# A change to a kernel

A Trainium2 kernel in Tile. Each change is traced through the code before it is run; then its result is given, and at the end why.

## The reference

~~~python
import numpy as np
def setup_inputs():
    batch, heads, seq, dim = 8, 8, 512, 64
    return {
        "q": np.random.randn(batch, heads, seq, dim).astype(np.float32),
        "k": np.random.randn(batch, heads, seq, dim).astype(np.float32),
    }
def reference(q: np.ndarray, k: np.ndarray) -> np.ndarray:
    scale = 1.0 / np.sqrt(q.shape[-1])
    return (np.einsum('bhqd,bhkd->bhqk', q, k) * scale).astype(np.float32)
import numpy as _np_drawn
_drawn = setup_inputs
def setup_inputs():
    _np_drawn.random.seed(56809997)
    return _drawn()
~~~

## The kernel

This version passes the check below.

~~~python
import concourse.bass as bass
import concourse.tile as tile
from concourse import bass_utils, mybir
def kernel_body(
    tc: tile.TileContext,
    q: bass.AP,
    k: bass.AP,
    out: bass.AP,
):
    nc = tc.nc
    B, H, S, D = q.shape
    scale = 1.0 / (D ** 0.5)
    P = 128
    Q = 32
    UNITS = B // 2
    G = H // 2
    M = P // (2 * H)
    R = S // M
    J = R // 2
    RO = 8
    U = S // RO
    JJ = J // RO
    PAIRS = RO
    ALL = 2 * B
    f32 = mybir.dt.float32
    bf16 = mybir.dt.bfloat16
    mult = mybir.AluOpType.mult
    names = ["ready", "zeroed", "pe", "next0", "next1", "act0", "act1", "dve0", "dve1"]
    sem = {name: nc.alloc_semaphore(name) for name in names}
    load_sems = [nc.alloc_semaphore(f"load{n}") for n in range(2 * UNITS)]
    parts = [load_sems[0]] + [nc.alloc_semaphore(f"load0_{n}") for n in range(1, 4)]
    store_sems = [nc.alloc_semaphore(f"store{n}") for n in range(3)]
    q_r = q.rearrange("(v b) (x s h) (m j) d -> v (s h m) (b x) (j d)", b=2, x=2, s=2, j=R)
    k_r = k.rearrange("(v b) (x s h) (m j) d -> v (s h m) (b x) (j d)", b=2, x=2, s=2, j=R)
    out_r = out.rearrange("(v b) (x s h) (u i) k -> v s b (h u) x (i k)", b=2, x=2, s=2, i=RO)
    bigs = [nc.alloc_sbuf_tensor(f"big{n}", [P, 2, RO, S], f32)[:] for n in range(3)]
    xb = nc.alloc_sbuf_tensor("xb", [P, 2 * UNITS, J, D, 2], bf16)[:]
    kT = nc.alloc_sbuf_tensor("kT", [P, 2 * G, S], bf16)[:]
    qz = nc.alloc_sbuf_tensor("qz", [P, 2 * G, RO, P], bf16)[:]
    pss = [nc.alloc_psum_tensor(f"ps{n}", [P, 2, S], f32)[:] for n in range(4)]
    xw = xb.rearrange("p n w d e -> p n (w d e)").bitcast(f32).rearrange(
        "p n (w d) -> p n w d", d=D)
    kw = kT.bitcast(f32)
    qw = qz.bitcast(f32)
    def xf(v):
        return bigs[(0, 1, 2, 1)[v]].rearrange("p x i k -> p (x i k)").rearrange(
            "p (x s c) -> p x s c", x=2, s=2)
    def store_buffer(g):
        return bigs[(0, 2, 1)[g % 3]]
    def rows(v, x):
        return (k_r, q_r)[x][v]
    def load(v, x):
        nc.sync.dma_start(out=xf(v)[:, x].rearrange("p s c -> p (s c)"), in_=rows(v, x)
                          ).then_inc(load_sems[2 * v + x], 16)
    def load_part(queue, n):
        dst = xf(0)[:, 0].rearrange("p s c -> p (s c)")[n:P:4]
        return queue.dma_start(out=dst, in_=rows(0, 0)[:, n]).then_inc(parts[n], 16)
    for n, queue in enumerate((nc.sync, nc.scalar)):
        tc.no_tile_sem_insts.add(load_part(queue, n).ins.name)
    tc.close()
    tc.compile()
    takers = ["act", "dve", "act", "act", "dve", "act", "dve", "act"]
    share = {who: takers.count(who) for who in ("act", "dve")}
    taken = [takers[:p + 1].count(takers[p]) for p in range(PAIRS)]
    for n in (2, 3):
        load_part(nc.sync, n)
    for n in range(1, 2 * (UNITS - 1)):
        load(n // 2, n % 2)
    nc.sync.sem_inc(sem["next0"], 1)
    for x in range(2):
        nc.sync.wait_ge(sem["ready"], 3 + x)
        load(UNITS - 1, x)
    for g in range(ALL):
        for who in ("act", "dve"):
            nc.sync.wait_ge(sem[f"{who}{g // 2 % 2}"], share[who] * (g % 2 + 1))
        nc.sync.dma_start(out=out_r[g // 4, g // 2 % 2, g % 2],
                          in_=store_buffer(g).rearrange("p x i k -> p x (i k)")
                          ).then_inc(store_sems[g % 3], 16)
        for later in ((1, 2) if g == 0 else (g + 2,)):
            if later < ALL:
                if later < 3:
                    nc.sync.wait_ge(sem["ready"], 4 + 2 * later)
                else:
                    nc.sync.wait_ge(store_sems[later % 3], later // 3 * 16)
                nc.sync.sem_inc(sem[f"next{later // 2 % 2}"], 1)
    for n in range(3):
        nc.sync.wait_ge(store_sems[n], 16 * len(range(n, ALL, 3)))
    for v in range(UNITS):
        for x in range(2):
            for part in [load_sems[2 * v + x]] if v or x else parts:
                nc.gpsimd.wait_ge(part, 16)
            for s in range(2):
                src = xf(v)[:, x, s]
                dst = xb[:, 2 * v + x]
                if x == 0:
                    src = src.rearrange("p (w e d) -> p w e d", e=2, d=D)
                    dst = dst[:, s * J // 2:(s + 1) * J // 2].rearrange("p w d e -> p w e d")
                else:
                    src = src.rearrange("p (jj e i d) -> p jj e i d", e=2, i=RO, d=D)
                    dst = dst.rearrange("p (i jj) d e -> p jj e i d", i=RO)[
                        :, s * JJ // 2:(s + 1) * JJ // 2]
                cast = nc.gpsimd.tensor_copy(out=dst, in_=src)
            cast.then_inc(sem["ready"], 1)
    pe = nc.tensor
    pe.wait_ge(sem["zeroed"], 2)
    with pe.Fori(0, ALL // 4):
        for t in range(4):
            two, r = divmod(t, 2)
            off = {1: ("act", 2 * share["act"]), 2: ("dve", 2 * share["dve"]), 3: ("next", 2)}
            for p in range(PAIRS):
                n, i = t * 2 + p // 4, p % 4 * 2
                ahead = (p + 4) % PAIRS
                of = t if p >= 4 else (t + 3) % 4
                for w in range(2):
                    if w == 0:
                        who = takers[ahead]
                        pe.wait_ge(sem[f"{who}{of // 2}"], of % 2 * share[who] + taken[ahead])
                    elif p == 0:
                        pe.wait_ge(sem[f"next{two}"], r + 1)
                    ins = pe.matmul(out=pss[p % 4][:, w, :], lhsT=qz[:, n, i + w], rhs=kT[:, n],
                                    start=True, stop=True)
                    if w == 0 and r == 1 and p in off:
                        ins.then_inc(sem[f"{off[p][0]}{1 - two}"], -off[p][1])
                ins.then_inc(sem["pe"], 1)
    def turn_keys(b, y):
        s = b % 2 * 2 * Q
        return nc.vector.transpose(
            out=kw[2 * y * Q:2 * (y + 1) * Q, b % 2 * G:(b % 2 + 1) * G].rearrange(
                "d g (m w) -> d w m g", w=J),
            in_=xw[s:s + 2 * Q, b // 2 * 2, :, y * Q:(y + 1) * Q])
    def turn_queries(b, y, h):
        s = (b % 2 * 2 + h) * Q
        d = (2 * y + h) * Q
        return nc.vector.transpose(
            out=qw[d:d + Q, b % 2 * G:(b % 2 + 1) * G, :, h * Q:(h + 1) * Q].rearrange(
                "d g i (m jj) -> d i jj m g", jj=JJ),
            in_=xw[s:s + Q, b // 2 * 2 + 1, :, y * Q:(y + 1) * Q].rearrange(
                "p (i jj) d -> p i jj d", i=RO))
    def steps(b):
        nc.vector.wait_ge(sem["ready"], b // 2 * 2 + 1)
        yield turn_keys(b, 0)
        yield turn_keys(b, 1)
        nc.vector.wait_ge(sem["ready"], b // 2 * 2 + 2)
        for y in range(2):
            for h in range(2):
                yield turn_queries(b, y, h)
    nc.vector.memset(qz, 0.0).then_inc(sem["zeroed"], 1)
    nc.vector.wait_ge(sem["zeroed"], 1)
    given = [("act1", 2 * share["act"]), ("dve1", 2 * share["dve"]), ("next1", 2)]
    for n, last in enumerate(steps(0)):
        if n < len(given):
            last.then_inc(sem[given[n][0]], given[n][1])
    last.then_inc(sem["zeroed"], 1)
    after = {(0, 1): 1, (0, 4): 1, (0, 6): 2, (1, 1): 2}
    coming = iter(())
    for pair in range(ALL * PAIRS):
        g, p = divmod(pair, PAIRS)
        o = store_buffer(g)[:, p // 4, p % 4 * 2:p % 4 * 2 + 2, :]
        ps = pss[pair % 4]
        if takers[p] == "act":
            nc.scalar.wait_ge(sem["pe"], pair + 1)
            freed = nc.scalar.mul(out=o, in_=ps, mul=scale)
        else:
            nc.vector.wait_ge(sem["pe"], pair + 1)
            freed = nc.vector.tensor_scalar(out=o, in0=ps, scalar1=scale, scalar2=None, op0=mult)
        freed.then_inc(sem[f"{takers[p]}{g // 2 % 2}"], 1)
        if p == 0 and g % 2 == 0 and g // 2 + 1 < 2 * UNITS:
            coming = steps(g // 2 + 1)
        for _ in range(after.get((g % 2, p), 0)):
            next(coming, None)
_INS = ['q', 'k']
_OUTS = [((8, 8, 512, 512), 'float32')]
def kernel(**inputs):
    import numpy as _np
    import concourse.bacc as _bacc
    import concourse.tile as _tile
    from concourse import mybir as _mybir
    from concourse.bass_utils import run_bass_kernel_spmd as _run
    nc = _bacc.Bacc("TRN2", target_bir_lowering=False, num_devices=1)
    arrays, args = {}, []
    for name in _INS:
        a = _np.ascontiguousarray(inputs[name])
        if a.dtype.kind in "iu":
            a = a.astype(_np.int64)
        arrays[f"in_{name}_dram"] = a
        args.append(nc.dram_tensor(f"in_{name}_dram", a.shape, _mybir.dt.from_np(a.dtype), kind="ExternalInput").ap())
    for i, (shape, dtype) in enumerate(_OUTS):
        dt = _mybir.dt.from_np(_np.dtype(dtype))
        args.append(nc.dram_tensor(f"out_{i}_dram", shape, dt, kind="ExternalOutput").ap())
    with _tile.TileContext(nc) as tc:
        kernel_body(tc, *args)
    r = _run(nc, [arrays], core_ids=[0])
    got = tuple(r.results[0][f"out_{i}_dram"] for i in range(len(_OUTS)))
    return got[0]
~~~

## The check

Each version is built for the chip and then run in the instruction-level simulator with its race detector on. The run must end, and the outputs must be finite and agree with the reference within bounds. A version can fail by a data race, a semaphore race, a deadlock, NaN or inf, wrong values, a read of memory that it has not written, or a refusal by the build. The simulator fills memory that was never written with NaN and refuses most reads of bytes that still belong to an earlier tile. Tile gives a tile its slot at its first write; tiles of one tag take their slots in the order in which the code first writes them, while other ready work may be reordered; a deadlock over slots is found when the kernel is built. The race detector takes semaphore waits and drains, with what follows from them, as order. Queue order serves between TensorE's matmuls and transposes, except in the row-tile case below; on another engine it does not order a compute instruction's write after an earlier compute instruction's read, whatever the distance. It also counts as data races, when nothing orders them, two engines on one PSUM bank and 32-partition quadrant, reads included; two matmuls from different row tiles of one tiling mode into one bank and quadrant; and two Pool instructions in which different Q7 cores both read or both write the same 16 partitions, the cores being counted from each operand's start partition. A wait on an engine's compute instruction covers its earlier compute instructions. Most reads of SBUF or PSUM bytes last written under another tensor's name are refused, padding included.

## Change 1, to the kernel above

~~~diff
--- before.py
+++ after.py
@@ -28,16 +28,15 @@
     names = ["ready", "zeroed", "pe", "next0", "next1", "act0", "act1", "dve0", "dve1"]
     sem = {name: nc.alloc_semaphore(name) for name in names}
     load_sems = [nc.alloc_semaphore(f"load{n}") for n in range(2 * UNITS)]
-    parts = [load_sems[0]] + [nc.alloc_semaphore(f"load0_{n}") for n in range(1, 4)]
+    halves = [load_sems[0], nc.alloc_semaphore("load0b")]
     store_sems = [nc.alloc_semaphore(f"store{n}") for n in range(3)]
-    q_r = q.rearrange("(v b) (x s h) (m j) d -> v (s h m) (b x) (j d)", b=2, x=2, s=2, j=R)
-    k_r = k.rearrange("(v b) (x s h) (m j) d -> v (s h m) (b x) (j d)", b=2, x=2, s=2, j=R)
+    out_0 = out.rearrange("b (h t x) (u i) k -> b t x h u (i k)", h=2, x=2, i=RO)
     out_r = out.rearrange("(v b) (x s h) (u i) k -> v s b (h u) x (i k)", b=2, x=2, s=2, i=RO)
     bigs = [nc.alloc_sbuf_tensor(f"big{n}", [P, 2, RO, S], f32)[:] for n in range(3)]
     xb = nc.alloc_sbuf_tensor("xb", [P, 2 * UNITS, J, D, 2], bf16)[:]
     kT = nc.alloc_sbuf_tensor("kT", [P, 2 * G, S], bf16)[:]
     qz = nc.alloc_sbuf_tensor("qz", [P, 2 * G, RO, P], bf16)[:]
-    pss = [nc.alloc_psum_tensor(f"ps{n}", [P, 2, S], f32)[:] for n in range(4)]
+    ps = nc.alloc_psum_tensor("ps", [P, RO, S], f32)[:]
     xw = xb.rearrange("p n w d e -> p n (w d e)").bitcast(f32).rearrange(
         "p n (w d) -> p n w d", d=D)
     kw = kT.bitcast(f32)
@@ -48,22 +47,24 @@
     def store_buffer(g):
         return bigs[(0, 2, 1)[g % 3]]
     def rows(v, x):
-        return (k_r, q_r)[x][v]
+        if v == 0:
+            return (k, q)[x][:2].rearrange("b g (m j) d -> (b g m) (j d)", j=R)
+        return (k, q)[x].rearrange(
+            "(v b) (x s h) (m j) d -> v (s h m) (b x) (j d)", b=2, x=2, s=2, j=R)[v]
     def load(v, x):
         nc.sync.dma_start(out=xf(v)[:, x].rearrange("p s c -> p (s c)"), in_=rows(v, x)
                           ).then_inc(load_sems[2 * v + x], 16)
-    def load_part(queue, n):
-        dst = xf(0)[:, 0].rearrange("p s c -> p (s c)")[n:P:4]
-        return queue.dma_start(out=dst, in_=rows(0, 0)[:, n]).then_inc(parts[n], 16)
-    for n, queue in enumerate((nc.sync, nc.scalar)):
-        tc.no_tile_sem_insts.add(load_part(queue, n).ins.name)
+    for s, queue in enumerate((nc.sync, nc.scalar)):
+        first_load = queue.dma_start(
+            out=xf(0)[:, 0, s], in_=rows(0, 0)[:, s * R * D // 2:(s + 1) * R * D // 2]
+        ).then_inc(halves[s], 16)
+        tc.no_tile_sem_insts.add(first_load.ins.name)
     tc.close()
     tc.compile()
-    takers = ["act", "dve", "act", "act", "dve", "act", "dve", "act"]
-    share = {who: takers.count(who) for who in ("act", "dve")}
-    taken = [takers[:p + 1].count(takers[p]) for p in range(PAIRS)]
-    for n in (2, 3):
-        load_part(nc.sync, n)
+    groups = [(0, 2, "dve"), (2, 3, "act"), (5, 3, "act")]
+    share = {"act": 4, "dve": 2}
+    def stored(n, tiles):
+        return sum(32 if g < 4 else 16 for g in range(n, tiles, 3))
     for n in range(1, 2 * (UNITS - 1)):
         load(n // 2, n % 2)
     nc.sync.sem_inc(sem["next0"], 1)
@@ -73,23 +74,30 @@
     for g in range(ALL):
         for who in ("act", "dve"):
             nc.sync.wait_ge(sem[f"{who}{g // 2 % 2}"], share[who] * (g % 2 + 1))
-        nc.sync.dma_start(out=out_r[g // 4, g // 2 % 2, g % 2],
-                          in_=store_buffer(g).rearrange("p x i k -> p x (i k)")
-                          ).then_inc(store_sems[g % 3], 16)
+        o = store_buffer(g).rearrange("p x i k -> p x (i k)")
+        if g < 4:
+            for x in range(2):
+                nc.sync.dma_start(out=out_0[g // 2, g % 2, x], in_=o[:, x]
+                                  ).then_inc(store_sems[g % 3], 16)
+        else:
+            nc.sync.dma_start(out=out_r[g // 4, g // 2 % 2, g % 2], in_=o
+                              ).then_inc(store_sems[g % 3], 16)
         for later in ((1, 2) if g == 0 else (g + 2,)):
             if later < ALL:
                 if later < 3:
                     nc.sync.wait_ge(sem["ready"], 4 + 2 * later)
                 else:
-                    nc.sync.wait_ge(store_sems[later % 3], later // 3 * 16)
+                    nc.sync.wait_ge(store_sems[later % 3], stored(later % 3, later))
                 nc.sync.sem_inc(sem[f"next{later // 2 % 2}"], 1)
     for n in range(3):
-        nc.sync.wait_ge(store_sems[n], 16 * len(range(n, ALL, 3)))
+        nc.sync.wait_ge(store_sems[n], stored(n, ALL))
     for v in range(UNITS):
         for x in range(2):
-            for part in [load_sems[2 * v + x]] if v or x else parts:
-                nc.gpsimd.wait_ge(part, 16)
+            if v or x:
+                nc.gpsimd.wait_ge(load_sems[2 * v + x], 16)
             for s in range(2):
+                if v == x == 0:
+                    nc.gpsimd.wait_ge(halves[s], 16)
                 src = xf(v)[:, x, s]
                 dst = xb[:, 2 * v + x]
                 if x == 0:
@@ -102,38 +110,45 @@
                 cast = nc.gpsimd.tensor_copy(out=dst, in_=src)
             cast.then_inc(sem["ready"], 1)
     pe = nc.tensor
+    waits, signals = {}, []
+    for i, rows_, who in groups:
+        waits[i] = (who, [w for _, _, w in groups[:groups.index((i, rows_, who)) + 1]].count(who))
+        signals.append(i + rows_ - 1)
+    per_half = {who: count // 2 for who, count in share.items()}
+    takes = {(0, 3): ("act", 2 * share["act"]), (1, 3): ("dve", 2 * share["dve"]), (1, 6): ("next", 2)}
     pe.wait_ge(sem["zeroed"], 2)
     with pe.Fori(0, ALL // 4):
         for t in range(4):
             two, r = divmod(t, 2)
-            off = {1: ("act", 2 * share["act"]), 2: ("dve", 2 * share["dve"]), 3: ("next", 2)}
-            for p in range(PAIRS):
-                n, i = t * 2 + p // 4, p % 4 * 2
-                ahead = (p + 4) % PAIRS
-                of = t if p >= 4 else (t + 3) % 4
-                for w in range(2):
-                    if w == 0:
-                        who = takers[ahead]
-                        pe.wait_ge(sem[f"{who}{of // 2}"], of % 2 * share[who] + taken[ahead])
-                    elif p == 0:
+            for x in range(2):
+                before = (2 * t + x - 1) % 8
+                for i in range(RO):
+                    if i in waits:
+                        who, count = waits[i]
+                        pe.wait_ge(sem[f"{who}{before // 4}"], before % 4 * per_half[who] + count)
+                    elif x == 0 and i == 1:
                         pe.wait_ge(sem[f"next{two}"], r + 1)
-                    ins = pe.matmul(out=pss[p % 4][:, w, :], lhsT=qz[:, n, i + w], rhs=kT[:, n],
+                    ins = pe.matmul(out=ps[:, i], lhsT=qz[:, 2 * t + x, i], rhs=kT[:, 2 * t + x],
                                     start=True, stop=True)
-                    if w == 0 and r == 1 and p in off:
-                        ins.then_inc(sem[f"{off[p][0]}{1 - two}"], -off[p][1])
-                ins.then_inc(sem["pe"], 1)
+                    if i in signals:
+                        ins.then_inc(sem["pe"], 1)
+                    elif r == 1 and (x, i) in takes:
+                        name, count = takes[x, i]
+                        ins.then_inc(sem[f"{name}{1 - two}"], -count)
+    def inside(b):
+        return "g m" if b < 2 else "m g"
     def turn_keys(b, y):
         s = b % 2 * 2 * Q
         return nc.vector.transpose(
             out=kw[2 * y * Q:2 * (y + 1) * Q, b % 2 * G:(b % 2 + 1) * G].rearrange(
-                "d g (m w) -> d w m g", w=J),
+                f"d g (m w) -> d w {inside(b)}", w=J),
             in_=xw[s:s + 2 * Q, b // 2 * 2, :, y * Q:(y + 1) * Q])
     def turn_queries(b, y, h):
         s = (b % 2 * 2 + h) * Q
         d = (2 * y + h) * Q
         return nc.vector.transpose(
             out=qw[d:d + Q, b % 2 * G:(b % 2 + 1) * G, :, h * Q:(h + 1) * Q].rearrange(
-                "d g i (m jj) -> d i jj m g", jj=JJ),
+                f"d g i (m jj) -> d i jj {inside(b)}", jj=JJ),
             in_=xw[s:s + Q, b // 2 * 2 + 1, :, y * Q:(y + 1) * Q].rearrange(
                 "p (i jj) d -> p i jj d", i=RO))
     def steps(b):
@@ -151,23 +166,25 @@
         if n < len(given):
             last.then_inc(sem[given[n][0]], given[n][1])
     last.then_inc(sem["zeroed"], 1)
-    after = {(0, 1): 1, (0, 4): 1, (0, 6): 2, (1, 1): 2}
     coming = iter(())
-    for pair in range(ALL * PAIRS):
-        g, p = divmod(pair, PAIRS)
-        o = store_buffer(g)[:, p // 4, p % 4 * 2:p % 4 * 2 + 2, :]
-        ps = pss[pair % 4]
-        if takers[p] == "act":
-            nc.scalar.wait_ge(sem["pe"], pair + 1)
-            freed = nc.scalar.mul(out=o, in_=ps, mul=scale)
-        else:
-            nc.vector.wait_ge(sem["pe"], pair + 1)
-            freed = nc.vector.tensor_scalar(out=o, in0=ps, scalar1=scale, scalar2=None, op0=mult)
-        freed.then_inc(sem[f"{takers[p]}{g // 2 % 2}"], 1)
-        if p == 0 and g % 2 == 0 and g // 2 + 1 < 2 * UNITS:
-            coming = steps(g // 2 + 1)
-        for _ in range(after.get((g % 2, p), 0)):
-            next(coming, None)
+    count = 0
+    for g in range(ALL):
+        for x in range(2):
+            for i, rows_, who in groups:
+                count += 1
+                engine = nc.scalar if who == "act" else nc.vector
+                engine.wait_ge(sem["pe"], count)
+                o, src = store_buffer(g)[:, x, i:i + rows_], ps[:, i:i + rows_]
+                if who == "act":
+                    freed = engine.mul(out=o, in_=src, mul=scale)
+                else:
+                    freed = engine.tensor_scalar(out=o, in0=src, scalar1=scale, scalar2=None,
+                                                 op0=mult)
+                freed.then_inc(sem[f"{who}{g // 2 % 2}"], 1)
+            if x == 0 and g % 2 == 0 and g // 2 + 1 < 2 * UNITS:
+                coming = steps(g // 2 + 1)
+            for _ in range(2 if (g % 2, x) != (1, 1) else 0):
+                next(coming, None)
 _INS = ['q', 'k']
 _OUTS = [((8, 8, 512, 512), 'float32')]
 def kernel(**inputs):
~~~

### Trace

1. The diff, hunk by hunk. Constants: UNITS=4, G=4, M=8, R=64, J=32, RO=8, ALL=16.
- Hunk 1: `parts` becomes `halves` (2 semaphores). `out_0` is new. Four `pss` become one `ps` of [128, 8, 512] f32.
- Hunk 2: `rows(0, x)` gets layout `(b g m)`. The first load is split by columns. `groups` and `stored` are new, and `share` is now act 4, dve 2.
- Hunk 3: tiles 0-3 are stored by two DMAs each, and the store waits use `stored`. The cast for half s waits on `halves[s]`.
- Hunk 4: the PE loop gets `waits`, `signals`, `takes`. The transposes get `inside(b)`.
- Hunk 5: evacuation goes in groups of 2, 3 and 3 banks. Transposes are issued two at a time.

2. Does the v=0 layout match the store? The partition is b·64 + head·8 + m. With head = h·4 + g this is b·64 + h·32 + g·8 + m. So `s = b % 2 * 2 * Q` picks the batch, the quadrant picks h, and inside a quadrant the order is "g m", which `inside(b)` returns for b<2. Slot `2*t + x` equals b·4 + (g%2)·2 + x for tile g, so head = (h t x), as `out_0` splits it. Tile 3, x=1 goes to `out_0[1, 1, 1]`: batch 1, heads 3 and 7, from slot 7. The destination [2, 64, 4096] holds 128×4096 elements in partition order (h u). Units v≥1 keep "m g" and `out_r`. The indices agree.

3. First load. `xf(0)[:, 0, s]` is [128, 2048], and the source columns are s·2048 to (s+1)·2048. Cast s reads only that half, after `wait_ge(halves[s], 16)`. Each semaphore has one DMA, so 16 means all bytes landed.

4. Store counts. stored(0,3)=32, stored(1,4)=32, stored(2,5)=32, stored(0,6)=64, stored(1,7)=48. The final totals are 128, 96 and 96. The wait for `later` is issued at g=later−2, when the newest DMA on that semaphore belongs to tile later−3. Every wait therefore asks for the full sum issued, and no partial count from two DMAs in flight can meet it.

5. PSUM. `ps` takes 8×2048 = 16384 bytes per partition, the same as 4×4096 before, and `ps[:, i]` is bank i. VectorE reads banks 0-1; ScalarE reads banks 2-4 and 5-7, which is 1536 elements, under its 4K PSUM limit. `waits` = {0: (dve,1), 2: (act,1), 5: (act,2)} and `signals` = [1, 4, 7].
- t=0, x=0: before=7, so dve1≥4, act1≥7, act1≥8, met by the given 4 and 8.
- t=0, x=1: before=0, so dve0≥1, act0≥1, act0≥2.
- t=2, x=0: before=3, so dve0≥4, act0≥7, act0≥8.

Each group of banks is rewritten only after its reader in the previous half has signalled. `count` runs 1 to 96, matching 3 signals × 32 halves. No bank is shared by two engines at once.

6. Transposes against kT and qz. `steps(g//2+1)` starts after VectorE's `wait_ge(sem["pe"], count)` for tile g, x=0, which covers all matmuls of tile g−1, the last readers of those slots. The six transposes go out at (0,0), (0,1) and (1,0). VectorE's evacuation at (1,1) follows them, and PE waits for it with dve≥4 at i=0 of the next tile. Both directions are ordered by those two waits.

7. The act and dve decrements. At t=1, act1 −8 sits on (0,3) and dve1 −4 on (1,3).
- SyncE's earlier waits: act1≥8 and dve1≥4 at g=4k−1 precede its increment of next0, which PE awaits at (0,1) with next0≥2.
- SyncE's next waits, at g=4k+2, follow act0≥8, which rests on the signal at (1,7).
- PE's next act1 wait is at t=2, (1,2), and its next dve1 wait at t=2, (1,0). Both follow act0≥7 at t=2, (0,2), which rests on the signal at t=1, (1,4).

All four pairs are closed by semaphores, and t=3 mirrors this for act0 and dve0.

8. The next decrement. `(1, 6): ("next", 2)` puts next1 −2 on the matmul at t=1, x=1, i=6. The values are 2 given, +1 from SyncE for later=2, then −2, leaving 1. PE's next wait is `pe.wait_ge(sem[f"next{two}"], r + 1)` at t=2, x=0, i=1, that is next1≥1. Is the decrement ordered before that wait?

Between them lie the matmuls (1,7) and t=2 (0,0). The only wait is dve0≥4 at (0,0). That increment comes from VectorE's evacuation of banks 0-1 of half (1,1), which waited for the signal at i=1 and so covers matmuls up to i=1, not i=6. The wait that covers i=6 is act0≥8 at t=2, i=5, four matmuls after the next1 wait.

In the passing version the decrement sat on p=3, and the wait at p=7 (`ahead`=3) awaited the evacuation of that very pair. That cover went away with the old loop.

The Trainium skill, page "PSUM — Partial Sum Buffer", states that matmuls start and complete in program order, and that an update attached to an instruction fires at its completion. It does not state that a later wait is evaluated after an earlier matmul completes. Until the −2 lands, next1 holds 2 or 3, and next1≥1 is met by the old value. So the wait can be met either by the stale count or by SyncE's new increment. The same holds for next0 at t=3 against t=0 of the following trip, so the pattern recurs seven times.

9. What follows if the stale count meets the wait? The signal at i=1 lets VectorE write `store_buffer(2)`, big1, without ready≥8, while unit 3 may still be staged there; on later trips the earlier store may still be reading. This overwrite needs particular timing, whereas the missing order is present on every schedule.

10. Deadlock? Tile 1 needs next0≥2, given at g=0 after ready≥6. Tile 2 needs ready≥8, and load v=3 is issued before the store loop. Per loop trip act gains 8 and loses 8, dve 4 and 4, next 2 and 2. Every wait can be reached.

11. Weighing. Layout, store counts, banks and transposes close. The open point is step 8: a decrement and a later wait on the same semaphore, linked only by TensorE queue order. The check lets queue order serve between TensorE instructions; if that extends to a completion update against a later wait, the version passes, closed by that rule alone. A wait gates the start of an instruction while the −2 fires at completion, so a report is somewhat more likely than a pass. The forecast is a semaphore race on next1 at t=2, x=0, i=1 of the first trip, ranked above the data race on big1 that could follow from it.

Verdict before the run: it fails with a semaphore race (chance of passing: 40 in 100).

### Result

The version failed with a semaphore race.

~~~text
SemaphoreRace: PE (I-260) waits for semaphore $104 next1 >= 1 but is not ordered after PE (I-255) (decremented it to 0), which can make it false again: on hardware the wait may pass before that, after it, or never.
~~~

## Trying a fix

Step 8 found this. PE (I-255) is the matmul of t=1, x=1, i=6 carrying next1 -2, and PE (I-260) is the next1 >= 1 wait at t=2, x=0, i=1. The repair must take the 2 off before a signal already covered by dve0 >= 4.

~~~diff
--- before.py
+++ after.py
@@ -116,5 +116,5 @@
         signals.append(i + rows_ - 1)
     per_half = {who: count // 2 for who, count in share.items()}
-    takes = {(0, 3): ("act", 2 * share["act"]), (1, 3): ("dve", 2 * share["dve"]), (1, 6): ("next", 2)}
+    takes = {(0, 3): ("act", 2 * share["act"]), (0, 6): ("next", 2), (1, 3): ("dve", 2 * share["dve"])}
     pe.wait_ge(sem["zeroed"], 2)
     with pe.Fori(0, ALL // 4):
~~~

The decrement now precedes the signals at (0,7) and (1,1). VectorE waits for the latter before the evacuation that makes dve0 reach 4, and PE awaits that count at t=2, (0,0), before next1. At t=3 the same chain runs through dve1 to next0. Position (0,6) carries no signal, so no increment is lost, and the last wait for 2 lies a half trip earlier. Counts stay the same. The remaining risk is a fault that the first report hid. Chance of passing: 90 in 100.

The patched version passed the check.

The run confirms that moving the decrement to (0,6) satisfies the check; the patched version was not run on a chip. The patch cures the fault for the decrement at t=1 and the wait at t=2 and, by the same line, for the decrement at t=3 and the wait at t=0 of the next trip. It adds no wait and gives up no part of the change. The cause's "must take the 2 off before a signal already covered" is too strong: an added wait covering the matmul at (1,6) would also supply the order.

## Why change 1 failed

The message gives the rule: a decrement that can make a wait false again must be ordered against that wait, even on one engine. Here the decrement comes first in the queue, so the wait must be ordered after its completion. Before the change, the wait at p=7 on the evacuation of pair p=3 supplied that order. The Trainium skill, page "PSUM — Partial Sum Buffer", states that an instruction's update fires at completion; whether a chip checks the later wait early enough to pass on the stale count was not run.

The trace in hindsight. Step 8 decided it: it found no cover for the decrement at (1,6) before the `next1` wait, and the cover lost at p=7.

Step 5's "No bank is shared by two engines at once" holds on recount. At x=0, i=1 the `elif` places the `next` wait after the matmul at i=0, which is harmless to banks. Step 7's four pairs hold too, and the patched version leaves them as they were.

The result settles step 11's doubt: the checker does not take TensorE queue order as ordering a completion decrement before a later wait. Of step 8's "2 or 3", the run had 2.

To carry over. When a semaphore decrement is moved to another matmul, find the waits on that semaphore, on every engine. Those that need the old count must be ordered before the decrement. Those meant for the new count must be ordered after its completion, through a wait that rests on a signal from that matmul or a later one, or through an explicit drain. For a wait that comes behind a matmul's decrement, queue order alone does not satisfy the checker.
